# Interleaving the first two projection groups (retention Q and K) unit by unit, with the input loads, operand splits, ring slots and Q rotation rescheduled to match

A Trainium2 kernel in raw Bass, reviewed for correctness before it was run.

## The reference

~~~python
import math
import jax
import jax.numpy as jnp
from jax import lax
import numpy as np
D_MODEL = 2048
BATCH = 1
SEQ = 256
DEPTH = 1
RET_QK_DIM = 128
RET_V_DIM = 256
RET_HEADS = D_MODEL // RET_V_DIM
RET_QK_WIDTH = RET_HEADS * RET_QK_DIM
RET_WIDTH = RET_HEADS * RET_V_DIM
CHUNK = 128
DIFF_HEAD_DIM = 128
DIFF_V_DIM = 2 * DIFF_HEAD_DIM
DIFF_HEADS = D_MODEL // DIFF_V_DIM
DIFF_QK_WIDTH = DIFF_HEADS * 2 * DIFF_HEAD_DIM
DIFF_WIDTH = DIFF_HEADS * DIFF_V_DIM
Q_BLOCK = 128
ROPE_THETA = 10000.0
NORM_EPS = 1e-6
SUBLN_EPS = 1e-5
SPLIT_SIZES = (RET_QK_WIDTH, RET_QK_WIDTH, RET_WIDTH, RET_WIDTH,
               DIFF_QK_WIDTH, DIFF_QK_WIDTH, DIFF_WIDTH, DIFF_WIDTH,
               D_MODEL, D_MODEL)
SPLIT_POINTS = tuple(int(v) for v in np.cumsum(SPLIT_SIZES)[:-1])
IN_WIDTH = int(sum(SPLIT_SIZES))
kernel_name = 'hybrid_retention_diffattn_gated_block'
def rmsnorm(x, w, eps):
    xf = x.astype(jnp.float32)
    y = xf * lax.rsqrt(jnp.mean(xf * xf, axis=-1, keepdims=True) + eps)
    if w is not None:
        y = y * w.astype(jnp.float32)
    return y.astype(x.dtype)
def rotary_tables(pos, inv_freq, dtype):
    ang = pos[:, None] * inv_freq[None, :]
    emb = jnp.concatenate([ang, ang], axis=-1)
    return jnp.cos(emb).astype(dtype)[:, None, :], jnp.sin(emb).astype(dtype)[:, None, :]
def rotate_half(x):
    x1, x2 = jnp.split(x, 2, axis=-1)
    return jnp.concatenate([-x2, x1], axis=-1)
def apply_rotary(x, cos, sin):
    return x * cos + rotate_half(x) * sin
def retention(q, k, v):
    b, s, h, dk = q.shape
    dv = v.shape[-1]
    n = s // CHUNK
    log_gamma = jnp.log1p(-jnp.exp2(-5.0 - jnp.arange(h, dtype=jnp.float32)))
    qc = q.reshape(b, n, CHUNK, h, dk)
    kc = k.reshape(b, n, CHUNK, h, dk)
    vc = v.reshape(b, n, CHUNK, h, dv)
    idx = jnp.arange(CHUNK, dtype=jnp.float32)
    rel = idx[:, None] - idx[None, :]
    decay_mask = jnp.where(rel >= 0.0,
                           jnp.exp(log_gamma[:, None, None] * jnp.maximum(rel, 0.0)[None]),
                           0.0)
    scores = jnp.einsum('bnqhd,bnkhd->bnhqk', qc, kc) * decay_mask
    o_intra = jnp.einsum('bnhqk,bnkhe->bnqhe', scores, vc)
    zeta = jnp.exp(log_gamma[None, :] * (CHUNK - 1.0 - idx)[:, None])
    kv = jnp.einsum('bnkhd,bnkhe->bnhde', kc, vc * zeta[:, :, None])
    chunk_decay = jnp.exp(log_gamma * CHUNK)[:, None, None]
    def step(state, kv_i):
        return state * chunk_decay + kv_i, state
    init = jnp.zeros((b, h, dk, dv), kv.dtype)
    _, prev = lax.scan(step, init, jnp.moveaxis(kv, 1, 0))
    prev = jnp.moveaxis(prev, 0, 1)
    xi = jnp.exp(log_gamma[None, :] * (idx + 1.0)[:, None])
    o_cross = jnp.einsum('bnqhd,bnhde->bnqhe', qc, prev) * xi[:, :, None]
    return (o_intra + o_cross).reshape(b, s, h, dv)
def diff_attention(q, k, v, lam):
    b, s, h, _, d = q.shape
    n = s // Q_BLOCK
    qb = (q * (d ** -0.5)).reshape(b, n, Q_BLOCK, h, 2, d)
    qb = jnp.moveaxis(qb, 1, 0)
    key_pos = jnp.arange(s)
    def block(args):
        q_blk, i = args
        q_pos = i * Q_BLOCK + jnp.arange(Q_BLOCK)
        scores = jnp.einsum('bqhcd,bkhcd->bhcqk', q_blk, k).astype(jnp.float32)
        causal = key_pos[None, :] <= q_pos[:, None]
        scores = jnp.where(causal, scores, -jnp.inf)
        probs = jax.nn.softmax(scores, axis=-1)
        attn = probs[:, :, 0] - lam * probs[:, :, 1]
        return jnp.einsum('bhqk,bkhe->bqhe', attn.astype(v.dtype), v)
    out = lax.map(block, (qb, jnp.arange(n)))
    return jnp.moveaxis(out, 0, 1).reshape(b, s, h, 2 * d)
def setup_inputs(seed: int = 0) -> dict:
    key = jax.random.key(seed)
    ks = jax.random.split(key, 12)
    f32 = jnp.float32
    x = jax.random.normal(ks[0], (BATCH, SEQ, D_MODEL), f32)
    norm_w = 1.0 + 0.02 * jax.random.normal(ks[1], (DEPTH, D_MODEL), f32)
    w_in = jax.random.normal(ks[2], (DEPTH, D_MODEL, IN_WIDTH), f32) * D_MODEL ** -0.5
    w_ret_up = jax.random.normal(ks[3], (DEPTH, RET_WIDTH, D_MODEL), f32) * RET_WIDTH ** -0.5
    w_diff_up = jax.random.normal(ks[4], (DEPTH, DIFF_WIDTH, D_MODEL), f32) * DIFF_WIDTH ** -0.5
    w_out = jax.random.normal(ks[5], (DEPTH, D_MODEL, D_MODEL), f32) * D_MODEL ** -0.5
    lambda_q1 = 0.1 * jax.random.normal(ks[6], (DEPTH, DIFF_HEAD_DIM), f32)
    lambda_k1 = 0.1 * jax.random.normal(ks[7], (DEPTH, DIFF_HEAD_DIM), f32)
    lambda_q2 = 0.1 * jax.random.normal(ks[8], (DEPTH, DIFF_HEAD_DIM), f32)
    lambda_k2 = 0.1 * jax.random.normal(ks[9], (DEPTH, DIFF_HEAD_DIM), f32)
    subln_w = 1.0 + 0.02 * jax.random.normal(ks[10], (DEPTH, DIFF_V_DIM), f32)
    final_norm_w = 1.0 + 0.02 * jax.random.normal(ks[11], (D_MODEL,), f32)
    return {'x': x, 'norm_w': norm_w, 'w_in': w_in, 'w_ret_up': w_ret_up,
            'w_diff_up': w_diff_up, 'w_out': w_out, 'lambda_q1': lambda_q1,
            'lambda_k1': lambda_k1, 'lambda_q2': lambda_q2, 'lambda_k2': lambda_k2,
            'subln_w': subln_w, 'final_norm_w': final_norm_w}
def reference(x, norm_w, w_in, w_ret_up, w_diff_up, w_out, lambda_q1, lambda_k1,
              lambda_q2, lambda_k2, subln_w, final_norm_w):
    b, s, _ = x.shape
    pos = jnp.arange(s, dtype=jnp.float32)
    ret_inv_freq = jnp.exp(-math.log(10000.0) * jnp.linspace(0.0, 1.0, RET_QK_DIM // 2, dtype=jnp.float32))
    rope_inv_freq = ROPE_THETA ** (-jnp.arange(0, DIFF_HEAD_DIM, 2, dtype=jnp.float32) / DIFF_HEAD_DIM)
    ret_cos, ret_sin = rotary_tables(pos, ret_inv_freq, x.dtype)
    rope_cos, rope_sin = rotary_tables(pos, rope_inv_freq, x.dtype)
    h = x
    for l in range(DEPTH):
        xn = rmsnorm(h, norm_w[l], NORM_EPS)
        proj = xn @ w_in[l]
        (rq, rk, rv, rz, dq, dk, dv, dz, g_ret, g_diff) = jnp.split(proj, SPLIT_POINTS, axis=-1)
        rq = apply_rotary(rq.reshape(b, s, RET_HEADS, RET_QK_DIM), ret_cos, ret_sin)
        rk = apply_rotary(rk.reshape(b, s, RET_HEADS, RET_QK_DIM) * (RET_QK_DIM ** -0.5), ret_cos, ret_sin)
        rv = rv.reshape(b, s, RET_HEADS, RET_V_DIM)
        o_ret = retention(rq, rk, rv).astype(h.dtype)
        o_ret = rmsnorm(o_ret, None, NORM_EPS).reshape(b, s, RET_WIDTH)
        o_ret = o_ret * jax.nn.silu(rz)
        dq = apply_rotary(dq.reshape(b, s, 2 * DIFF_HEADS, DIFF_HEAD_DIM), rope_cos, rope_sin)
        dk = apply_rotary(dk.reshape(b, s, 2 * DIFF_HEADS, DIFF_HEAD_DIM), rope_cos, rope_sin)
        dq = dq.reshape(b, s, DIFF_HEADS, 2, DIFF_HEAD_DIM)
        dk = dk.reshape(b, s, DIFF_HEADS, 2, DIFF_HEAD_DIM)
        dv = dv.reshape(b, s, DIFF_HEADS, DIFF_V_DIM)
        lam_init = 0.8 - 0.6 * math.exp(-0.3 * l)
        lam = (jnp.exp(jnp.sum(lambda_q1[l].astype(jnp.float32) * lambda_k1[l].astype(jnp.float32)))
               - jnp.exp(jnp.sum(lambda_q2[l].astype(jnp.float32) * lambda_k2[l].astype(jnp.float32)))
               + lam_init)
        o_diff = diff_attention(dq, dk, dv, lam).astype(h.dtype)
        o_diff = rmsnorm(o_diff, subln_w[l], SUBLN_EPS) * (1.0 - lam_init)
        o_diff = o_diff.reshape(b, s, DIFF_WIDTH) * jax.nn.silu(dz)
        mixed = (jax.nn.sigmoid(g_ret) * (o_ret @ w_ret_up[l])
                 + jax.nn.sigmoid(g_diff) * (o_diff @ w_diff_up[l]))
        h = h + mixed @ w_out[l]
    return rmsnorm(h, final_norm_w, NORM_EPS)
_drawn_inputs = setup_inputs
def setup_inputs(seed=0):
    import zlib
    import numpy as np
    out = dict(_drawn_inputs(seed))
    spreads = {}
    factors = {'norm_w': 3.48,
     'lambda_q1': 30.988,
     'lambda_q2': 4.15,
     'lambda_k2': 5.648,
     'subln_w': 22.432,
     'final_norm_w': 8.457,
     'lambda_k1': 2.671}
    for name, (base, spread) in spreads.items():
        noise = np.random.default_rng([zlib.crc32(name.encode()), seed]).standard_normal(out[name].shape)
        drawn = base * np.exp(spread * noise) if base else spread * noise
        out[name] = jnp.asarray(drawn.astype(out[name].dtype))
    for name, factor in factors.items():
        out[name] = (out[name] * factor).astype(out[name].dtype)
    return out
~~~

## The kernel before

This version passed the check below.

Parts that the change does not touch are left out, as marked.

~~~python
from contextlib import ExitStack
import numpy as np
import concourse.bass as bass
from concourse import mybir
P = 128
F32 = mybir.dt.float32
F32R = mybir.dt.float32r
ALU = mybir.AluOpType
ACT = mybir.ActivationFunctionType
AX_X = mybir.AxisListType.X
TOKENS, D = 256, 2048
BLOCKS = TOKENS // P
KT = D // P
COLS = 512
KU = 2
UNITS = KT // KU
RING = 4
AHEAD = 3
GROUPS_D = D // COLS
QK = 128
V = 256
HEADS = D // V
QT = COLS // QK
RQ, RK, RV, RZ = 0, 1024, 2048, 4096
DQ, DK, DV, DZ = 6144, 8192, 10240, 12288
G_RET, G_DIFF = 14336, 16384
LAM_INIT = 0.2
NORM_EPS, SUBLN_EPS = 1e-6, 1e-5
MOST_NEGATIVE = -3.4028234663852886e38
RET_ITS, RET_G = 2, 8
UP_ITS, UP_G = 2, 2
DIFF_ITS, DIFF_G = 4, 5
U_RET = 0
U_UP = U_RET + RET_ITS * RET_G * UNITS
U_DIFF = U_UP + UP_ITS * UP_G * UNITS
U_TAIL = U_DIFF + DIFF_ITS * DIFF_G * UNITS
U_OUT = U_TAIL + GROUPS_D * UNITS
U_END = U_OUT + GROUPS_D * UNITS
X_HALVES = 2
X_NORM_STEPS = 3
FIRST = UNITS - AHEAD
SQUARE = 32
STRIPS = P // SQUARE
TURN = 16 * STRIPS
WARM_UPS = 20
TURN_LAG = AHEAD + RING + 1
def weight_groups():
    for it in range(RET_ITS):
        for first, step in ((RQ, COLS), (RK, COLS), (RZ, 2 * COLS), (RZ + COLS, 2 * COLS), (RV, 2 * COLS),
                            (RV + COLS, 2 * COLS), (G_RET, 2 * COLS), (G_RET + COLS, 2 * COLS)):
            yield "in", it * step + first
    for j in range(GROUPS_D):
        yield "ret_up", j * COLS
    for it in range(DIFF_ITS):
        for first in (DQ, DK, DZ, DV, G_DIFF):
            yield "in", it * COLS + first
    for name in ("diff_up", "out"):
        for j in range(GROUPS_D):
            yield name, j * COLS
def ret_uses(it, j):
    return it * 4 + (1 + j)
def up_uses(it, j):
    return it + (9 + j)
def diff_uses_low(it, j):
    return it * 2 + (11 + j)
def diff_uses_high(it, j):
    return it * 4 + (9 + j)
def ret_turns(it, j):
    return it * 4 + j
def diff_turns(it, j):
    return RET_ITS * 4 + it * 4 + j
def tail_turns(j):
    return RET_ITS * 4 + DIFF_ITS * 4 + j
def tail_uses_low(j):
    return 19 + j
def tail_banks(g):
    return 2 - 2 * (g % 2)
def diff_fills_67(it, j):
    return it * 3 + (9 + j)
def build(nc, x, x_t, norm_w, w_in, w_ret_up, w_diff_up, w_out, lambda_q1, lambda_k1, lambda_q2,
          lambda_k2, subln_w, final_norm_w, rope, decay, causal, out):
# ... lines 82 to 84 left out
    with ExitStack() as ctx:
        def sb(name, shape, dt=F32):
            return ctx.enter_context(nc.sbuf_tensor(name, shape, dt))
        def sem(name):
            return ctx.enter_context(nc.semaphore(name))
# ... lines 90 to 138 left out
        bank = [ctx.enter_context(nc.psum_tensor(f"bank{b}", [P, COLS], F32)) for b in range(8)]
# ... lines 140 to 179 left out
        attn_ready = sem("attn_ready")
        squares_ready = [sem("squares_ready0"), sem("squares_ready1")]
        turned = [sem("turned0"), sem("turned1")]
        ot_lo_ready = sem("ot_lo_ready")
# ... lines 184 to 194 left out
        def scores_t(m):
            return probs[:, m * 3 * P:(m + 1) * 3 * P]
        def attn_of(a):
            return v_sb[:, a, COLS:COLS + 3 * P]
        def attn_t(a):
            return zs[:, a, COLS:COLS + 3 * P]
        def attn_keys(a, x):
            return attn_t(a).rearrange("p (t x) -> p t x", x=3)[:, :, x]
        def mixed_t(half):
            both = rot[:, :, :].rearrange("p b (t m) -> p m b t", m=QT)
            return both[:, 2 * half:2 * half + 2, :, :]
        def tokens_of(t, m, b0, b1):
            return t[:, b0 * P:b1 * P, m]
        def load_x_t(eng, j, pairs):
            ks = slice(KU * j, KU * (j + pairs))
            eng.dma_start(xt_raw[:, ks, :], x_t[:, ks, :]).then_inc(xt_landed[j], 16)
        def load_rope(eng, kinds, landed):
            eng.dma_start(rope_sb[:, kinds, :, :], rope[kinds].rearrange("s (b p) c -> p s b c", p=P)) \
               .then_inc(landed, 16)
        block = ctx.enter_context(nc.Block())
        @block.sync
        def _(sp):
            def load_unit(w, n, u, col):
                s = u % RING
                sp.wait_ge(units_split, 2 * (n + 1))
                if n == 0:
                    sp.dma_start(xt_raw[:, 0, :], x_t[:, 0, :]).then_inc(first_x_landed, 16)
                    sp.dma_start(raw[:, s, 0, :], w[:, 0, col:col + COLS]).then_inc(half_landed, 16)
                    sp.dma_start(xt_raw[:, 1:KU, :], x_t[:, 1:KU, :]).then_inc(xt_landed[0], 16)
                    sp.dma_start(raw[:, s, 1:KU, :], w[:, 1:KU, col:col + COLS]).then_inc(raw_landed[s], 16)
                else:
                    sp.dma_start(raw[:, s, :, :], w[:, u * KU:(u + 1) * KU, col:col + COLS]) \
                      .then_inc(raw_landed[s], 16)
            def turn(slot, event, dst, size):
                sp.wait_ge(squares_ready[slot], event + 1)
                for i in range(STRIPS):
                    rows = slice(i * SQUARE, (i + 1) * SQUARE)
                    sp.dma_start(dst[:, i, :], squares_t[rows, slot, 0:STRIPS * size].rearrange("c (j e) -> c j e", j=STRIPS)) \
                      .then_inc(turned[slot], 16)
            def turn_qk(t, b, event):
                turn(b, event, t[:, b * P:(b + 1) * P, :].rearrange("p (i r) m -> p i (r m)", i=STRIPS), QT * SQUARE)
            def turn_head(m, event, head):
                if head >= 2:
                    sp.wait_ge(ot_lo_ready, head - 1)
                turn(m % 2, event, rot[:, m % 2, :].rearrange("p (i e) -> p i e", i=STRIPS), P)
            def turn_attn(a, event):
                turn(a, event, attn_t(a).rearrange("p (i e) -> p i e", i=STRIPS), 3 * SQUARE)
            def turn_mixed(j, b):
                if j:
                    sp.wait_ge(mt_lo_ready, 2 * j)
                turn(b, tail_turns(j), rot[:, b, :].rearrange("p (i e) -> p i e", i=STRIPS), P)
            for g, (name, col) in enumerate(weight_groups()):
                for u in range(UNITS):
                    n = g * UNITS + u
                    behind = n - TURN_LAG
                    if U_RET <= behind < U_UP:
                        it, s = (behind - U_RET) // (RET_G * UNITS), (behind - U_RET) % (RET_G * UNITS)
                        if s in (10, 11):
                            turn_qk(qT, s - 10, ret_turns(it, 0))
                        if s in (16, 17):
                            turn_qk(kT, s - 16, ret_turns(it, 1))
                        if s in (45, 46, 53, 54):
                            m = {45: 0, 46: 1, 53: 2, 54: 3}[s]
                            turn_head(m, ret_turns(it, 2 + m // 2), it * 4 + m)
                    if U_DIFF <= behind < U_TAIL:
                        it, s = (behind - U_DIFF) // (DIFF_G * UNITS), (behind - U_DIFF) % (DIFF_G * UNITS)
                        if s in (8, 9):
                            turn_qk(qT, s - 8, diff_turns(it, 0))
                        if s in (16, 17):
                            turn_qk(kT, s - 16, diff_turns(it, 1))
                        if s in (26, 28):
                            turn_attn((s - 26) // 2, diff_turns(it, 2))
                        if s in (36, 37):
                            turn_head(s - 36, diff_turns(it, 3), it * 2 + (HEADS + s - 36))
                    if U_TAIL <= behind < U_OUT + UNITS:
                        j, u_behind = (behind - U_TAIL) // UNITS - 1, (behind - U_TAIL) % UNITS
                        if j >= 0 and u_behind == 1:
                            for b in range(BLOCKS):
                                turn_mixed(j, b)
                    if n in (1, 2, 3):
                        load_x_t(sp, n, 1)
                    if n in (4, 5):
                        load_x_t(sp, 2 * n - 4, 2)
                    load_unit(weight[name], n, u, col)
                    if n in (7, 8):
                        b = n - 7
                        sp.dma_start(gate[:, b, :], x[b * P:(b + 1) * P, :]).then_inc(x_landed, 16)
                    if n == 9:
                        load_rope(sp, slice(0, 1), rope_landed[0])
                    if n == 33:
                        load_rope(sp, slice(1, 3), rope_landed[1])
                    if n == 14:
                        sp.dma_start(decay_sb[:], decay).then_inc(decay_landed, 16)
                    if n == 34:
                        sp.dma_start(sub08[:, :], subln_w.broadcast_to([P, V])).then_inc(tables_landed, 16)
                        sp.dma_start(causal_sb[:], causal).then_inc(tables_landed, 16)
                    if n == 35:
                        sp.dma_start(lam_a[0:1, :], lambda_q1).then_inc(lambda_landed, 16)
                        sp.dma_start(lam_a[1:2, :], lambda_q2).then_inc(lambda_landed, 16)
                        sp.dma_start(lam_b[0:1, :], lambda_k1).then_inc(lambda_landed, 16)
                        sp.dma_start(lam_b[1:2, :], lambda_k2).then_inc(lambda_landed, 16)
            for b in range(BLOCKS):
                for i in range(GROUPS_D // 2):
                    for y_ready in (y_even, y_odd):
                        c = 2 * i + (y_ready is y_odd)
                        sp.wait_ge(y_ready, b * (GROUPS_D // 2) + i + 1)
                        cols = slice(c * COLS, (c + 1) * COLS)
                        sp.dma_start(out[b * P:(b + 1) * P, cols], mixed[:, b, cols]).then_inc(stored, 16)
            sp.wait_ge(stored, 16 * BLOCKS * GROUPS_D)
        @block.gpsimd
        def _(pool):
# ... lines 306 to 357 left out
        def _(act):
            act.dma_start(norm_col[:, :], norm_w).then_inc(norm_w_landed, 16)
            act.wait_ge(pool_consts_ready, 3)
            act.activation(warm[:, :], minus_half[:, :], ACT.Sigmoid)
            def split_hi(n, u):
                s = u % RING
                act.wait_ge(units_done, n + 1)
                act.wait_ge(raw_landed[s], (n - s) * 4 + 16)
                act.activation(w_hi[:, s, :, :], raw[:, s, :, :], ACT.Copy).then_inc(hi_ready, 1)
            def group_done(n_last):
                act.wait_ge(units_done, n_last + (RING + 1))
            def sigmoid_z(n_last, banks, half):
                group_done(n_last)
# ... lines 371 to 374 left out
            def read_v(n_last, banks, half):
                group_done(n_last)
                for b in range(BLOCKS):
                    act.activation(v_sb[:, b, half * COLS:(half + 1) * COLS], bank[banks + b][:, :], ACT.Copy,
                                   scale=x_rstd[:, b:b + 1]) \
                       .then_inc(drained[banks + b], 1)
            def sigmoid_gate(n_last, banks, dst, col):
                group_done(n_last)
                for b in range(BLOCKS):
                    act.activation(dst[:, b, col:col + COLS], bank[banks + b][:, :], ACT.Sigmoid,
                                   scale=x_rstd[:, b:b + 1]) \
                       .then_inc(drained[banks + b], 1)
            def squares(m, fills):
# ... lines 388 to 391 left out
                last.then_inc(squares_done, 1)
            def read_ot_hi(m, head, event):
                act.wait_ge(turned[m % 2], TURN * (event + 1))
                act.activation(ot_hi[:, head * 2:head * 2 + 2, :].rearrange("p k (b t) -> p (k b) t", b=BLOCKS),
                               rot[:, m % 2, :].rearrange("p (t k) -> p k t", t=P), ACT.Copy) \
                   .then_inc(ot_hi_ready, 1)
            def xt_hi_tile(k):
                act.activation(xt_hi[:, k, :], xt_raw[:, k, :], ACT.Copy, scale=norm_col[:, k:k + 1]) \
                   .then_inc(xt_hi_ready, 1)
            def square_x(b):
                act.wait_ge(x_landed, 16 * (b + 1))
                for h in range(X_HALVES):
                    part = gate[:, b, h * (D // X_HALVES):(h + 1) * (D // X_HALVES)]
                    last = act.activation(part, part, ACT.Square, accum_out=x_part[:, h, b:b + 1])
                last.then_inc(x_squared, 1)
            act.wait_ge(norm_w_landed, 16)
            act.wait_ge(first_x_landed, 16)
            xt_hi_tile(0)
            act.wait_ge(half_landed, 16)
            act.activation(w_hi[:, 0, 0, :], raw[:, 0, 0, :], ACT.Copy).then_inc(half_hi_ready, 1)
            act.wait_ge(xt_landed[0], 16)
            for k in range(1, KU):
                xt_hi_tile(k)
            act.wait_ge(raw_landed[0], 16)
            act.activation(w_hi[:, 0, 1:KU, :], raw[:, 0, 1:KU, :], ACT.Copy).then_inc(hi_ready, 1)
            for j in range(1, UNITS):
                act.wait_ge(xt_landed[xt_chunk(j)], 16)
                for k in range(KU * j, KU * (j + 1)):
                    xt_hi_tile(k)
                split_hi(j, j)
            for it in range(RET_ITS):
                n0 = it * (RET_G * UNITS) + U_RET
                for s in range(FIRST, FIRST + RET_G * UNITS):
                    if s == RET_G * UNITS:
                        sigmoid_gate(n0 + 63, 2, mixed, it * (2 * COLS) + COLS)
                    split_hi(n0 + (s + AHEAD), (s + AHEAD) % UNITS)
                    if it == 0 and s in (6, 7):
                        square_x(s - 6)
                    if s == 24:
                        act.wait_ge(x_norm_step, X_NORM_STEPS)
                        sigmoid_z(n0 + 23, 0, 0)
                    if s == 32:
                        sigmoid_z(n0 + 31, 2, 1)
                    if s == 40:
                        read_v(n0 + 39, 0, 0)
                    if s in (44, 52):
                        for m in range(2 * (s // 52), 2 * (s // 52) + 2):
                            squares(m, ret_uses(it, 2 + m // 2))
                    if s in (49, 50):
                        read_ot_hi(s - 49, it * 4 + (s - 49), ret_turns(it, 2))
                    if s == 48:
                        read_v(n0 + 47, 2, 1)
                    if s in (57, 58):
                        read_ot_hi(s - 55, it * 4 + (s - 55), ret_turns(it, 3))
                    if s == 56:
                        sigmoid_gate(n0 + 55, 0, mixed, it * (2 * COLS))
            act.wait_ge(lam_step, 1)
            act.activation(lam_dot[:, 1:2], lam_dot[:, 0:1], ACT.Exp).then_inc(lam_step, 1)
            for it in range(UP_ITS):
                n0 = it * (UP_G * UNITS) + U_UP
                for s in range(FIRST, FIRST + UP_G * UNITS):
                    split_hi(n0 + (s + AHEAD), (s + AHEAD) % UNITS)
            for it in range(DIFF_ITS):
                n0 = it * (DIFF_G * UNITS) + U_DIFF
                for s in range(FIRST, FIRST + DIFF_G * UNITS):
                    if s == DIFF_G * UNITS:
                        sigmoid_gate(n0 + 39, 0, gate, it * COLS)
                    split_hi(n0 + (s + AHEAD), (s + AHEAD) % UNITS)
                    if s == DIFF_G * UNITS + 1:
                        for a in range(2):
                            read_ot_hi(a, it * 2 + a, diff_turns(it, 3))
                    if s in (24, 26):
                        a = (s - 24) // 2
                        act.wait_ge(neg_max_ready, it * 2 + (a + 1))
                        for j, (c0, c1) in enumerate(((0, 256), (256, 512), (512, 640), (640, 768))):
                            p = probs[:, a * 6 * P + c0:a * 6 * P + c1]
                            last = act.activation(p, p, ACT.Exp, bias=neg_max[:, a, j:j + 1],
# ... lines 469 to 489 left out
            for s in range(FIRST, 2 * GROUPS_D * UNITS):
                if U_TAIL + s + AHEAD < U_END:
                    split_hi(U_TAIL + s + AHEAD, (s + AHEAD) % UNITS)
                g, u = s // UNITS, s % UNITS
                if 1 <= g <= GROUPS_D and u == 4:
                    read_mt_hi(g - 1, 0)
                    read_mt_hi(g - 1, 1)
                if g == GROUPS_D and u == 5:
                    act.wait_ge(mixed_ready, 2 * GROUPS_D)
                    act.dma_start(gate[:, :, :], x.rearrange("(b p) n -> p b n", p=P)).then_inc(x_again, 16)
                    act.dma_start(zs[:, :, :].rearrange("p b n -> p (b n)"), final_norm_w.rearrange("(a n) -> a n", a=1).broadcast_to([P, D])) \
                       .then_inc(x_again, 16)
                if g > GROUPS_D and u == 1:
                    for b in range(BLOCKS):
                        square_h(g - GROUPS_D - 1, b)
            for b in range(BLOCKS):
                square_h(GROUPS_D - 1, b)
                act.wait_ge(h_weighted, 2 * (GROUPS_D - 1) + b + 1)
                act.wait_ge(h_norm_step, 3 * b + 3)
                for c in (1, 3):
# ... lines 510 to 512 left out
        def _(dve):
            dve.sem_inc(units_split, 2 * RING)
            for b in range(8):
                dve.sem_inc(drained[b], 1)
            def split_lo(n, u):
                s = u % RING
                dve.wait_ge(hi_ready, n + 1)
                dve.tensor_tensor(w_lo[:, s, :, :], raw[:, s, :, :], w_hi[:, s, :, :].bitcast(F32), ALU.subtract) \
                   .then_inc(units_split, 2)
            def group_done(n_last):
                dve.wait_ge(units_done, n_last + (RING + 1))
            def turn_squares(slot, event, src, size):
                if event:
                    dve.wait_ge(turned[slot], TURN * event)
                dve.transpose(squares_t[:, slot, 0:STRIPS * size].rearrange("p (j c n) -> p j n c", j=STRIPS, c=SQUARE),
                              src.rearrange("p (n c j) -> p j n c", c=SQUARE, j=STRIPS)).then_inc(squares_ready[slot], 1)
            def rotate(kind, r, banks, uses, b, event):
                if b == 1:
                    dve.wait_ge(squares_ready[0], event + 1)
                src = bank[banks + b]
                cos = rope_sb[:, kind, b, 0:64].unsqueeze(1).broadcast_to([P, 2 * QT, 64])
                sin = rope_sb[:, kind, b, 64:192].rearrange("p (s d) -> p s d", s=2).unsqueeze(1) \
                    .broadcast_to([P, QT, 2, 64])
                dve.tensor_tensor(rot[:, 0, :].rearrange("p (g d) -> p g d", d=64),
                                  src[:, :].rearrange("p (g d) -> p g d", d=64), cos, ALU.mult) \
                   .then_inc(rot_parts, 1)
                dve.tensor_tensor(rot[:, 1, :].rearrange("p (m s d) -> p m s d", s=2, d=64),
                                  src[:, :].rearrange("p (m s d) -> p m s d", s=2, d=64)[:, :, ::-1, :],
                                  sin, ALU.mult).then_inc(drained[banks + b], 1)
                dve.wait_ge(rot_parts, r + 1)
                dve.wait_ge(drained[banks + b], uses + 1)
                dve.tensor_tensor(rot[:, 0, :], rot[:, 0, :], rot[:, 1, :], ALU.add).then_inc(rot_ready, 1)
                dve.wait_ge(rot_ready, r + 1)
                turn_squares(b, event, rot[:, 0, :], P)
            def gate_z(count, banks, half):
                for b in range(BLOCKS):
                    z = zs[:, b, half * COLS:(half + 1) * COLS]
                    dve.wait_ge(z_sigmoid, count + (b + 1))
                    dve.scalar_tensor_tensor(out=z, in0=z, scalar=x_rstd[:, b:b + 1], in1=bank[banks + b][:, :],
                                             op0=ALU.mult, op1=ALU.mult).then_inc(drained[banks + b], 1)
            def norm_head(m, head, zcol, uses, event):
                src = bank[6 + m % 2]
                dve.wait_ge(rstd_ready, head + 1)
# ... lines 556 to 561 left out
                dve.wait_ge(drained[6 + m % 2], uses + 1)
                turn_squares(m % 2, event, normed[:, m % 2, :, :, :].rearrange("p e b t -> p (e b t)"), P)
            def read_ot_lo(m, head, count):
                dve.wait_ge(ot_hi_ready, count + 1)
# ... lines 566 to 571 left out
            dve.memset(lam_sign[0:1, :], -1.0).then_inc(lam_sign_step, 1)
            def xt_lo_tile(k):
                dve.wait_ge(xt_hi_ready, k + 1)
                dve.scalar_tensor_tensor(out=xt_lo[:, k, :], in0=xt_raw[:, k, :], scalar=norm_col[:, k:k + 1],
                                         in1=xt_hi[:, k, :].bitcast(F32), op0=ALU.mult, op1=ALU.subtract) \
                   .then_inc(xt_lo_ready, 1)
            xt_lo_tile(0)
            dve.wait_ge(half_hi_ready, 1)
            dve.tensor_tensor(w_lo[:, 0, 0, :], raw[:, 0, 0, :], w_hi[:, 0, 0, :].bitcast(F32), ALU.subtract) \
               .then_inc(units_split, 1)
            for k in range(1, KU):
                xt_lo_tile(k)
            dve.wait_ge(hi_ready, 1)
            dve.tensor_tensor(w_lo[:, 0, 1:KU, :], raw[:, 0, 1:KU, :], w_hi[:, 0, 1:KU, :].bitcast(F32), ALU.subtract) \
               .then_inc(units_split, 1)
            for j in range(1, UNITS):
                for k in range(KU * j, KU * (j + 1)):
                    xt_lo_tile(k)
                split_lo(j, j)
            for it in range(RET_ITS):
                n0 = it * (RET_G * UNITS) + U_RET
                for s in range(FIRST, FIRST + RET_G * UNITS):
                    split_lo(n0 + (s + AHEAD), (s + AHEAD) % UNITS)
                    if s == 10:
                        dve.wait_ge(rope_ready, BLOCKS)
                    if s in (10, 11):
                        group_done(n0 + 7)
                        rotate(0, it * 4 + (s - 10), 0, ret_uses(it, 0), s - 10, ret_turns(it, 0))
                    if s in (16, 17):
                        group_done(n0 + 15)
                        rotate(0, it * 4 + (s - 14), 2, ret_uses(it, 0), s - 16, ret_turns(it, 1))
                    for m in {25: (0, 1), 28: (2, 3)}.get(s, ()):
                        if m == 0:
                            dve.wait_ge(decay_landed, 16)
                        src = bank[6 + m % 2]
                        dve.wait_ge(filled[6 + m % 2], ret_uses(it, m // 2) + 1)
                        head = decay_sb[:, it * 4 + m, :]
                        dve.tensor_tensor(scores_t(m)[:, 0:2 * P], src[:, 0:2 * P], head, ALU.mult)
                        dve.tensor_tensor(scores_t(m)[:, 2 * P:3 * P], src[:, 2 * P:3 * P], head[:, 0:P], ALU.mult) \
                           .then_inc(drained[6 + m % 2], 1)
# ... lines 612 to 615 left out
                    if s in (45, 46, 53, 54):
                        m = {45: 0, 46: 1, 53: 2, 54: 3}[s]
                        if s in (45, 53):
                            for b in range(BLOCKS):
                                dve.wait_ge(drained[2 * (m // 2) + b], ret_uses(it, 1) + 1)
                        norm_head(m, it * 4 + m, m * V, ret_uses(it, 2 + m // 2), ret_turns(it, 2 + m // 2))
                    if s in (50, 51, 58, 59):
                        m = {50: 0, 51: 1, 58: 2, 59: 3}[s]
# ... lines 624 to 629 left out
            dve.tensor_scalar(sub08[:, :], sub08[:, :], 1.0 - LAM_INIT, None, ALU.mult).then_inc(sub_ready, 1)
            def merge_ret(n_last, banks, col):
                group_done(n_last)
                for b in range(BLOCKS):
                    part = mixed[:, b, col:col + COLS]
                    dve.tensor_tensor(part, part, bank[banks + b][:, :], ALU.mult).then_inc(drained[banks + b], 1)
            for it in range(UP_ITS):
# ... lines 637 to 724 left out
            def add_residual(j, b):
                cols = slice(j * COLS, (j + 1) * COLS)
                bk = tail_banks(j) + b
                dve.tensor_tensor(gate[:, b, cols], gate[:, b, cols], bank[bk][:, :], ALU.add).then_inc(h_ready, 1)
                dve.wait_ge(h_ready, 2 * j + b + 1)
                dve.sem_inc(drained[bk], 1)
            for s in range(FIRST, 2 * GROUPS_D * UNITS):
# ... lines 732 to 734 left out
                if 1 <= g <= GROUPS_D:
# ... lines 736 to 739 left out
                    if u == 4:
                        read_mt_lo(g - 1, 0)
                        read_mt_lo(g - 1, 1)
                if g > GROUPS_D and u == 0:
                    dve.wait_ge(x_again, 32)
                    group_done(U_TAIL + g * UNITS - 1)
                    for b in range(BLOCKS):
                        add_residual(g - GROUPS_D - 1, b)
            j = GROUPS_D - 1
            cols = slice(j * COLS, (j + 1) * COLS)
            final_w = zs[:, :, :].rearrange("p b n -> p (b n)")
            for b in range(BLOCKS):
                dve.wait_ge(filled[tail_banks(j) + b], 2)
                add_residual(j, b)
                if b == 0:
# ... lines 755 to 764 left out
                    y = mixed[:, b, c * COLS:(c + 1) * COLS]
                    dve.tensor_scalar(y, y, h_rstd[:, b:b + 1], None, ALU.mult).then_inc(y_even, 1)
        @block.tensor
        def _(pe):
            pe.sem_inc(units_done, RING)
            for b in range(8):
                pe.sem_inc(filled[b], 1)
            def start_group(banks, uses):
                for b in range(BLOCKS):
                    pe.wait_ge(drained[banks + b], uses)
            def unit(n, u, banks, left_hi, left_lo):
                for kk in range(KU):
                    if n < UNITS:
                        pe.wait_ge(xt_lo_ready, KU * n + kk + 1)
                    if kk == 0 or u == 0:
                        pe.wait_ge(units_split, 2 * n + (2 * RING + (1 if u == 0 and kk == 0 else 2)))
                    for b in range(BLOCKS):
                        mm = three_passes(u, kk, banks + b, b, left_hi, left_lo)
                mm.then_inc(units_done, 1)
            def three_passes(u, kk, bk, b, left_hi, left_lo):
                s, k = u % RING, u * KU + kk
                hi, lo = left_hi[:, k, b * P:(b + 1) * P], left_lo[:, k, b * P:(b + 1) * P]
                pe.matmul(bank[bk][:, :], hi, w_hi[:, s, kk, :], start=k == 0, stop=False)
                pe.matmul(bank[bk][:, :], hi, w_lo[:, s, kk, :], start=False, stop=False)
                return pe.matmul(bank[bk][:, :], lo, w_hi[:, s, kk, :], start=False, stop=k == KT - 1)
            def weights_by_v(dst, v_col, q0k0, q1k0, q1k1):
                v0, v1 = v_sb[:, 0, v_col:v_col + V], v_sb[:, 1, v_col:v_col + V]
                pe.matmul(dst[:, 0:V], q0k0, v0, start=True, stop=True)
                pe.matmul(dst[:, V:2 * V], q1k0, v0, start=True, stop=False)
                return pe.matmul(dst[:, V:2 * V], q1k1, v1, start=False, stop=True)
            pe.wait_ge(ident_ready, 2)
            for i in range(WARM_UPS):
                pe.transpose(bank[7][:, 0:P], ident[:, :], ident[:, :])
            for it in range(RET_ITS):
                n0 = it * (RET_G * UNITS) + U_RET
                for s in range(RET_G * UNITS):
                    g, u = s // UNITS, s % UNITS
                    if u == 0:
                        start_group(2 * (g % 2), ret_uses(it, g // 2))
                    unit(n0 + s, u, 2 * (g % 2), xt_hi, xt_lo)
                    if s in (24, 27):
                        for m in range(2 * (s // 27), 2 * (s // 27) + 2):
                            for b in range(BLOCKS):
                                pe.wait_ge(turned[b], TURN * (ret_turns(it, 1) + 1))
                            pe.wait_ge(drained[6 + m % 2], ret_uses(it, m // 2))
                            dst = bank[6 + m % 2]
                            pe.matmul(dst[:, 0:2 * P], tokens_of(kT, m, 0, 1), tokens_of(qT, m, 0, 2), start=True, stop=True)
                            pe.matmul(dst[:, 2 * P:3 * P], tokens_of(kT, m, 1, 2), tokens_of(qT, m, 1, 2), start=True, stop=True) \
                              .then_inc(filled[6 + m % 2], 1)
                    if s in (43, 51):
                        for m in range(2 * (s // 51), 2 * (s // 51) + 2):
                            for b in range(BLOCKS):
                                pe.wait_ge(drained[2 * (m // 2) + b], ret_uses(it, 3))
                            pe.wait_ge(drained[6 + m % 2], ret_uses(it, 2 + m // 2))
                            st = scores_t(m)
                            weights_by_v(bank[6 + m % 2], m * V, st[:, 0:P], st[:, P:2 * P], st[:, 2 * P:3 * P]) \
# ... lines 821 to 832 left out
            for it in range(DIFF_ITS):
                n0 = it * (DIFF_G * UNITS) + U_DIFF
                for s in range(DIFF_G * UNITS):
# ... lines 836 to 840 left out
                    if s in (22, 24):
# ... lines 842 to 845 left out
                        for c in range(2):
                            mm = pe.matmul(bank[6][:, c * 2 * P:(c + 1) * 2 * P], tokens_of(qT, 2 * a + c, 1, 2),
                                           tokens_of(kT, 2 * a + c, 0, 2), start=True, stop=True)
                        mm.then_inc(filled[6], 1)
                        for c in range(2):
                            mm = pe.matmul(bank[7][:, c * P:(c + 1) * P], tokens_of(qT, 2 * a + c, 0, 1),
                                           tokens_of(kT, 2 * a + c, 0, 1), start=True, stop=True)
                        mm.then_inc(filled[7], 1)
                    if s == 34:
                        for a in range(2):
# ... lines 856 to 859 left out
                            weights_by_v(bank[6 + a], a * V, attn_keys(a, 2), attn_keys(a, 0), attn_keys(a, 1)) \
                                .then_inc(filled[6 + a], 1)
            for s in range(2 * GROUPS_D * UNITS - RING):
                g, u = s // UNITS, s % UNITS
                banks = tail_banks(g)
                if u == 0:
                    start_group(banks, tail_uses_low(g // 2))
                if g == 0 and u in (0, 6):
                    pe.wait_ge(ot_lo_ready, 2 * HEADS - 2 + 2 * (u // 6))
                if g == GROUPS_D and u in (0, 6):
                    pe.wait_ge(mt_lo_ready, 2 * GROUPS_D - 2 + 2 * (u // 6))
                if g < GROUPS_D:
                    unit(U_TAIL + s, u, banks, ot_hi, ot_lo)
                else:
                    unit(U_TAIL + s, u, banks, xt_hi, xt_lo)
            for b in range(BLOCKS):
                for u in range(UNITS - RING, UNITS):
                    if b == 0:
                        pe.wait_ge(units_split, 2 * (U_END - UNITS + u + (RING + 1)))
                    for kk in range(KU):
                        mm = three_passes(u, kk, tail_banks(GROUPS_D - 1) + b, b, xt_hi, xt_lo)
                mm.then_inc(filled[tail_banks(GROUPS_D - 1) + b], 1)
def xt_chunk(j):
    return j if j < 4 else j - j % 2
def shape_constants():
    f = np.float32
    pos = np.arange(TOKENS, dtype=f)
    half = QK // 2
    inv_ret = np.exp(f(-np.log(10000.0)) * np.linspace(0.0, 1.0, half, dtype=f)).astype(f)
    inv_rope = (f(10000.0) ** (-np.arange(0, QK, 2, dtype=f) / f(QK))).astype(f)
    rope = np.empty((3, TOKENS, 3 * half), f)
    for i, (inv, scale) in enumerate(((inv_ret, 1.0), (inv_rope, QK ** -0.5), (inv_rope, 1.0))):
        angle = (pos[:, None] * inv[None, :]).astype(f).astype(np.float64)
        rope[i] = np.concatenate([np.cos(angle), -np.sin(angle), np.sin(angle)], axis=1) * scale
# ... lines 894 to 898 left out
    causal[:, P:] = np.where(np.arange(P)[None, :] <= np.arange(P)[:, None], 0.0, MOST_NEGATIVE)
    return {"rope": rope, "decay": decay, "causal": causal}
_INS = ["x", "x_t", "norm_w", "w_in", "w_ret_up", "w_diff_up", "w_out", "lambda_q1", "lambda_k1", "lambda_q2",
        "lambda_k2", "subln_w", "final_norm_w"]
def kernel(**inputs):
# ... lines 904 to 908 left out
    for name in _INS:
        a = np.ascontiguousarray(x_by_k if name == "x_t" else inputs[name])
        if name in ("x", "w_in", "w_ret_up", "w_diff_up", "w_out"):
            a = a.reshape(a.shape[1:])
# ... lines 913 to 916 left out
    args = [nc.dram_tensor(f"{n}_dram", a.shape, mybir.dt.from_np(a.dtype), kind="ExternalInput").ap()
            for n, a in arrays.items()]
    out = nc.dram_tensor("out_dram", (TOKENS, D), F32, kind="ExternalOutput").ap()
# ... lines 920 to 923 left out
~~~

## The change

The kernel's opening is bound by loads: each unit of the first projection group needs both a slice of weights and a slice of transposed x. The change alternates units of the retention Q and K groups for the first half of K, so each x pair serves two weight units before the next is needed. It then finishes Q and then K. Ring slots now follow the global unit number, the x, rope and decay loads move later, and Q's rotation in the first pass moves from step 10 to step 12. An extra wait in `rotate` keeps the shared scratch safe now that the Q and K rotations lie closer together.

~~~diff
--- before.py
+++ after.py
@@ -38,13 +38,25 @@
 U_END = U_OUT + GROUPS_D * UNITS
 X_HALVES = 2
 X_NORM_STEPS = 3
 FIRST = UNITS - AHEAD
+ROTATE_Q = (12, 10)
 SQUARE = 32
 STRIPS = P // SQUARE
 TURN = 16 * STRIPS
 WARM_UPS = 20
 TURN_LAG = AHEAD + RING + 1
+def pair_order():
+    for u in range(UNITS // 2):
+        for g in range(2):
+            yield g, u
+    for g in range(2):
+        for u in range(UNITS // 2, UNITS):
+            yield g, u
+PAIR = tuple(pair_order())
+X_PAIR_AT = {PAIR.index((0, j)): j for j in range(UNITS)}
+def unit_at(n):
+    return PAIR[n] if n < 2 * UNITS else (n // UNITS, n % UNITS)
 def weight_groups():
     for it in range(RET_ITS):
         for first, step in ((RQ, COLS), (RK, COLS), (RZ, 2 * COLS), (RZ + COLS, 2 * COLS), (RV, 2 * COLS),
                             (RV + COLS, 2 * COLS), (G_RET, 2 * COLS), (G_RET + COLS, 2 * COLS)):
@@ -214,9 +226,9 @@
         block = ctx.enter_context(nc.Block())
         @block.sync
         def _(sp):
             def load_unit(w, n, u, col):
-                s = u % RING
+                s = n % RING
                 sp.wait_ge(units_split, 2 * (n + 1))
                 if n == 0:
                     sp.dma_start(xt_raw[:, 0, :], x_t[:, 0, :]).then_inc(first_x_landed, 16)
                     sp.dma_start(raw[:, s, 0, :], w[:, 0, col:col + COLS]).then_inc(half_landed, 16)
@@ -242,16 +254,18 @@
             def turn_mixed(j, b):
                 if j:
                     sp.wait_ge(mt_lo_ready, 2 * j)
                 turn(b, tail_turns(j), rot[:, b, :].rearrange("p (i e) -> p i e", i=STRIPS), P)
-            for g, (name, col) in enumerate(weight_groups()):
-                for u in range(UNITS):
-                    n = g * UNITS + u
+            groups = tuple(weight_groups())
+            for turn_of in range(len(groups)):
+                for n in range(turn_of * UNITS, (turn_of + 1) * UNITS):
+                    g, u = unit_at(n)
+                    name, col = groups[g]
                     behind = n - TURN_LAG
                     if U_RET <= behind < U_UP:
                         it, s = (behind - U_RET) // (RET_G * UNITS), (behind - U_RET) % (RET_G * UNITS)
-                        if s in (10, 11):
-                            turn_qk(qT, s - 10, ret_turns(it, 0))
+                        if s in (ROTATE_Q[it], ROTATE_Q[it] + 1):
+                            turn_qk(qT, s - ROTATE_Q[it], ret_turns(it, 0))
                         if s in (16, 17):
                             turn_qk(kT, s - 16, ret_turns(it, 1))
                         if s in (45, 46, 53, 54):
                             m = {45: 0, 46: 1, 53: 2, 54: 3}[s]
@@ -270,21 +284,21 @@
                         j, u_behind = (behind - U_TAIL) // UNITS - 1, (behind - U_TAIL) % UNITS
                         if j >= 0 and u_behind == 1:
                             for b in range(BLOCKS):
                                 turn_mixed(j, b)
-                    if n in (1, 2, 3):
-                        load_x_t(sp, n, 1)
-                    if n in (4, 5):
-                        load_x_t(sp, 2 * n - 4, 2)
+                    if n in (2, 4, 6):
+                        load_x_t(sp, n // 2, 1)
+                    if n in (7, 9):
+                        load_x_t(sp, n - 3, 2)
                     load_unit(weight[name], n, u, col)
-                    if n in (7, 8):
-                        b = n - 7
+                    if n in (10, 11):
+                        b = n - 10
                         sp.dma_start(gate[:, b, :], x[b * P:(b + 1) * P, :]).then_inc(x_landed, 16)
-                    if n == 9:
+                    if n == 12:
                         load_rope(sp, slice(0, 1), rope_landed[0])
                     if n == 33:
                         load_rope(sp, slice(1, 3), rope_landed[1])
-                    if n == 14:
+                    if n == 15:
                         sp.dma_start(decay_sb[:], decay).then_inc(decay_landed, 16)
                     if n == 34:
                         sp.dma_start(sub08[:, :], subln_w.broadcast_to([P, V])).then_inc(tables_landed, 16)
                         sp.dma_start(causal_sb[:], causal).then_inc(tables_landed, 16)
@@ -413,21 +427,26 @@
             for k in range(1, KU):
                 xt_hi_tile(k)
             act.wait_ge(raw_landed[0], 16)
             act.activation(w_hi[:, 0, 1:KU, :], raw[:, 0, 1:KU, :], ACT.Copy).then_inc(hi_ready, 1)
-            for j in range(1, UNITS):
+            def xt_hi_pair(j):
                 act.wait_ge(xt_landed[xt_chunk(j)], 16)
                 for k in range(KU * j, KU * (j + 1)):
                     xt_hi_tile(k)
-                split_hi(j, j)
+            for n in range(1, UNITS):
+                if n in X_PAIR_AT:
+                    xt_hi_pair(X_PAIR_AT[n])
+                split_hi(n, n)
             for it in range(RET_ITS):
                 n0 = it * (RET_G * UNITS) + U_RET
                 for s in range(FIRST, FIRST + RET_G * UNITS):
                     if s == RET_G * UNITS:
                         sigmoid_gate(n0 + 63, 2, mixed, it * (2 * COLS) + COLS)
+                    if n0 + (s + AHEAD) in X_PAIR_AT:
+                        xt_hi_pair(X_PAIR_AT[n0 + (s + AHEAD)])
                     split_hi(n0 + (s + AHEAD), (s + AHEAD) % UNITS)
-                    if it == 0 and s in (6, 7):
-                        square_x(s - 6)
+                    if it == 0 and s in (9, 10):
+                        square_x(s - 9)
                     if s == 24:
                         act.wait_ge(x_norm_step, X_NORM_STEPS)
                         sigmoid_z(n0 + 23, 0, 0)
                     if s == 32:
@@ -528,8 +547,10 @@
                               src.rearrange("p (n c j) -> p j n c", c=SQUARE, j=STRIPS)).then_inc(squares_ready[slot], 1)
             def rotate(kind, r, banks, uses, b, event):
                 if b == 1:
                     dve.wait_ge(squares_ready[0], event + 1)
+                elif event:
+                    dve.wait_ge(squares_ready[1], event)
                 src = bank[banks + b]
                 cos = rope_sb[:, kind, b, 0:64].unsqueeze(1).broadcast_to([P, 2 * QT, 64])
                 sin = rope_sb[:, kind, b, 64:192].rearrange("p (s d) -> p s d", s=2).unsqueeze(1) \
                     .broadcast_to([P, QT, 2, 64])
@@ -583,21 +604,26 @@
                 xt_lo_tile(k)
             dve.wait_ge(hi_ready, 1)
             dve.tensor_tensor(w_lo[:, 0, 1:KU, :], raw[:, 0, 1:KU, :], w_hi[:, 0, 1:KU, :].bitcast(F32), ALU.subtract) \
                .then_inc(units_split, 1)
-            for j in range(1, UNITS):
-                for k in range(KU * j, KU * (j + 1)):
-                    xt_lo_tile(k)
-                split_lo(j, j)
+            for n in range(1, UNITS):
+                if n in X_PAIR_AT:
+                    for k in range(KU * X_PAIR_AT[n], KU * (X_PAIR_AT[n] + 1)):
+                        xt_lo_tile(k)
+                split_lo(n, n)
             for it in range(RET_ITS):
                 n0 = it * (RET_G * UNITS) + U_RET
+                q0 = ROTATE_Q[it]
                 for s in range(FIRST, FIRST + RET_G * UNITS):
+                    if n0 + (s + AHEAD) in X_PAIR_AT:
+                        for k in range(KU * X_PAIR_AT[n0 + (s + AHEAD)], KU * (X_PAIR_AT[n0 + (s + AHEAD)] + 1)):
+                            xt_lo_tile(k)
                     split_lo(n0 + (s + AHEAD), (s + AHEAD) % UNITS)
-                    if s == 10:
+                    if s == q0:
                         dve.wait_ge(rope_ready, BLOCKS)
-                    if s in (10, 11):
-                        group_done(n0 + 7)
-                        rotate(0, it * 4 + (s - 10), 0, ret_uses(it, 0), s - 10, ret_turns(it, 0))
+                    if s in (q0, q0 + 1):
+                        group_done(n0 + q0 - 1 if it == 0 else n0 + 7)
+                        rotate(0, it * 4 + (s - q0), 0, ret_uses(it, 0), s - q0, ret_turns(it, 0))
                     if s in (16, 17):
                         group_done(n0 + 15)
                         rotate(0, it * 4 + (s - 14), 2, ret_uses(it, 0), s - 16, ret_turns(it, 1))
                     for m in {25: (0, 1), 28: (2, 3)}.get(s, ()):
@@ -773,17 +799,17 @@
                 for b in range(BLOCKS):
                     pe.wait_ge(drained[banks + b], uses)
             def unit(n, u, banks, left_hi, left_lo):
                 for kk in range(KU):
-                    if n < UNITS:
-                        pe.wait_ge(xt_lo_ready, KU * n + kk + 1)
+                    if n in X_PAIR_AT:
+                        pe.wait_ge(xt_lo_ready, KU * u + kk + 1)
                     if kk == 0 or u == 0:
                         pe.wait_ge(units_split, 2 * n + (2 * RING + (1 if u == 0 and kk == 0 else 2)))
                     for b in range(BLOCKS):
-                        mm = three_passes(u, kk, banks + b, b, left_hi, left_lo)
+                        mm = three_passes(n % RING, u, kk, banks + b, b, left_hi, left_lo)
                 mm.then_inc(units_done, 1)
-            def three_passes(u, kk, bk, b, left_hi, left_lo):
-                s, k = u % RING, u * KU + kk
+            def three_passes(s, u, kk, bk, b, left_hi, left_lo):
+                k = u * KU + kk
                 hi, lo = left_hi[:, k, b * P:(b + 1) * P], left_lo[:, k, b * P:(b + 1) * P]
                 pe.matmul(bank[bk][:, :], hi, w_hi[:, s, kk, :], start=k == 0, stop=False)
                 pe.matmul(bank[bk][:, :], hi, w_lo[:, s, kk, :], start=False, stop=False)
                 return pe.matmul(bank[bk][:, :], lo, w_hi[:, s, kk, :], start=False, stop=k == KT - 1)
@@ -797,9 +823,9 @@
                 pe.transpose(bank[7][:, 0:P], ident[:, :], ident[:, :])
             for it in range(RET_ITS):
                 n0 = it * (RET_G * UNITS) + U_RET
                 for s in range(RET_G * UNITS):
-                    g, u = s // UNITS, s % UNITS
+                    g, u = unit_at(s) if it == 0 else (s // UNITS, s % UNITS)
                     if u == 0:
                         start_group(2 * (g % 2), ret_uses(it, g // 2))
                     unit(n0 + s, u, 2 * (g % 2), xt_hi, xt_lo)
                     if s in (24, 27):
@@ -876,9 +902,9 @@
                 for u in range(UNITS - RING, UNITS):
                     if b == 0:
                         pe.wait_ge(units_split, 2 * (U_END - UNITS + u + (RING + 1)))
                     for kk in range(KU):
-                        mm = three_passes(u, kk, tail_banks(GROUPS_D - 1) + b, b, xt_hi, xt_lo)
+                        mm = three_passes(u % RING, u, kk, tail_banks(GROUPS_D - 1) + b, b, xt_hi, xt_lo)
                 mm.then_inc(filled[tail_banks(GROUPS_D - 1) + b], 1)
 def xt_chunk(j):
     return j if j < 4 else j - j % 2
 def shape_constants():
~~~

## The check

The check is the build for the chip, then a run in the instruction-level simulator with its race detector on. The run must end, and the outputs must be finite and agree with the reference within bounds. The ways it can end:

A. it passes
B. a data race: two accesses to the same memory (SBUF, PSUM or DRAM) that nothing orders, a PSUM bank conflict among them
C. a semaphore race: a wait that different increments can meet, or an increment or clear that is not ordered with a wait and can change what the wait sees
D. deadlock or hang: instructions wait on each other for ever, whether the build finds the cycle, the simulator stops, or the run times out
E. NaN or inf turns up in an output or on the way
F. wrong values: finite, but they differ from the reference by more than the check allows
G. a read of memory that was never written or still holds another tile's data, or an access out of bounds
H. the build refuses the kernel: no space, an operand or instruction that the hardware rules do not allow, or a check of the builder such as low-precision accumulation
I. the chip stops the program with an error

## The review, before the run

**Unit order.** With `UNITS` = 8, `PAIR` is (0,0),(1,0),(0,1),(1,1),(0,2),(1,2),(0,3),(1,3), then (0,4..7), then (1,4..7). `X_PAIR_AT` is {0:0, 2:1, 4:2, 6:3, 8:4, 9:5, 10:6, 11:7}. SP and PE both take g and u from `unit_at`, so weights and x slices agree.

**Ring slots.** SP uses `n % RING` and PE passes `n % RING`. ACT and DVE pass `n` or `(s + AHEAD) % UNITS` and reduce it mod 4. Every `n0` is a multiple of 8, so all four agree. Load n waits for `2 * (n + 1)` with 8 preset, so unit n-4 is split first. `split_hi` waits `units_done >= n + 1` with 4 preset, so PE has finished n-4. The tail's `u % RING` also matches.

**The half-unit wait.** Unit n=1 now has u=0, so PE waits `units_split >= 11` at kk=0. Unit 0 leaves the count at 10 and `split_lo(1)` adds 2 at once. The wait is therefore met only when unit 1 is whole.

**x operands.**
- Pairs 1, 2 and 3 load at n=2, 4, 6. Pairs 4-5 load at n=7 and pairs 6-7 at n=9, each before its first use at 2, 4, 6, 8 and 10.
- `xt_chunk` still maps 5 to 4 and 7 to 6.
- ACT and DVE cover 2, 4, 6 in the opening loop and 8..11 at s=5..8 of the first pass. With n0=64 no key matches.
- PE waits `KU * u + kk + 1` on first use. Units 1, 3, 5, 7 and 12..15 reuse pairs already waited for on the same queue.

**PSUM.** Q accumulates in banks 0-1 and K in banks 2-3. The two open groups never share a bank, so `start=k == 0` in one cannot clear the other's bits. Q ends at n=11, and `group_done(n0 + q0 - 1)` waits for 16 = 4 + 12 units. K ends at n=15, as its unchanged wait assumes. Group 2 starts at s=16 and waits `drained[0..1] >= 2`, which the Q rotation supplies.

**Scratch in `rotate` (least trusted).** Q's second transpose of `rot[:, 0, :]` now follows `split_lo(16)`. K's `group_done(15)` only proves `split_lo(15)`, so the old indirect ordering is gone. The new `dve.wait_ge(squares_ready[1], event)` restores it. Each event adds one to each slot: K of pass 0 needs 1, Q of pass 1 needs 4, and the first diff rotation needs 8 = 2 × 4. Each increment precedes its wait in DVE order. `rot[:, 1, :]` is covered by the `rot_ready` wait, and `squares_t` by `turned >= TURN * event`.

**Deadlock.**
- DVE at s=12 waits for `rope_ready`. That presumably needs the rope load (n=12, units 0..8 split) and `square_x(1)` on ACT after `split_hi(13)` (units 0..9 done). Neither needs DVE past s=12.
- SP turns Q at n=20 and 21, waiting for squares made at DVE s=12 and 13.
- DVE's K rotation at s=16 waits for the turn issued before load 20. SP gets there once units 0..15 are split.
- At s=17, turn 21 needs only units 0..16 split. No cycle closes.

**Late loads.** The gate loads of x at n=10 and 11, used at s=9 and 10, keep the same distance as the old 7/8 and 6/7, so `x_landed` is shared exactly as before. The decay load at n=15 follows the split of units 0..11, by which point every `xt_raw` read is over, even if storage is shared in the omitted allocations. Rope at n=12 is only a concern if it shares storage with `xt_raw`. The old position (n=9, before all pairs were consumed) argues against that.

**Shapes and numerics.** Both `three_passes` calls shown have the new argument. Each bank still receives its products in the same k order, so values should be unchanged. No new dtype or operand form appears.

Chances: A 92%, B 3%, C 1%, D 2%, E 0.3%, F 0.7%, G 0.5%, H 0.4%, I 0.1%.

Forecast: A

## The result

The version passed the check. It also gave the right result on a Trainium2 chip.

## An earlier try

An earlier version of this change failed with a data race:

~~~text
RaceCondition: Single-core race (core 0)
WRITE(rot) without proper synchronization with prior op READ(rot) which is DVE instruction #44, but this WRITE is only synchronized with DVE instructions through #43.
Prior Instruction I-2824 : DVE StreamTranspose wait:S[rot_ready]>=2 out=[dt.float32@squares_t_set+512:[[1024, 128], [128, 4], [1, 4], [4, 32]]] in=[dt.float32@rot_set:[[1024, 128], [1, 4], [4, 128]]]  update:S[squares_ready1]++1
Current Instruction I-2832 : DVE TensorTensor wait:S[units_done]>=20 out=[dt.float32@rot_set:[[1024, 128], [1, 512]]] in=[dt.float32@bank2_set:[[512, 128], [1, 512]], dt.float32@rope_sb_set:[[1152, 128], [0, 8], [1, 64]]] op=AluOpType.mult  update:S[rot_parts]++1
~~~

From that version to this one:

~~~diff
--- before.py
+++ after.py
@@ -542,18 +542,20 @@
                 dve.wait_ge(units_done, n_last + (RING + 1))
             def turn_squares(slot, event, src, size):
                 if event:
                     dve.wait_ge(turned[slot], TURN * event)
                 dve.transpose(squares_t[:, slot, 0:STRIPS * size].rearrange("p (j c n) -> p j n c", j=STRIPS, c=SQUARE),
                               src.rearrange("p (n c j) -> p j n c", c=SQUARE, j=STRIPS)).then_inc(squares_ready[slot], 1)
             def rotate(kind, r, banks, uses, b, event):
                 if b == 1:
                     dve.wait_ge(squares_ready[0], event + 1)
+                elif event:
+                    dve.wait_ge(squares_ready[1], event)
                 src = bank[banks + b]
                 cos = rope_sb[:, kind, b, 0:64].unsqueeze(1).broadcast_to([P, 2 * QT, 64])
                 sin = rope_sb[:, kind, b, 64:192].rearrange("p (s d) -> p s d", s=2).unsqueeze(1) \
                     .broadcast_to([P, QT, 2, 64])
                 dve.tensor_tensor(rot[:, 0, :].rearrange("p (g d) -> p g d", d=64),
                                   src[:, :].rearrange("p (g d) -> p g d", d=64), cos, ALU.mult) \
                    .then_inc(rot_parts, 1)
                 dve.tensor_tensor(rot[:, 1, :].rearrange("p (m s d) -> p m s d", s=2, d=64),
                                   src[:, :].rearrange("p (m s d) -> p m s d", s=2, d=64)[:, :, ::-1, :],
~~~

## Which parts matter

Each of these was run through the same check:

- the change without its part at lines 218 to 253 (from `s = u % RING`) of the kernel before: gave wrong values ("output 0 (1, 256, 2048): relative error 5.467e-02 (under 2e-2 is asked for); farthest at (0, 68, 1454): -10.930086135864258 for -8.624902725219727")
- the change without its part at lines 532 to 778 (from `src = bank[banks + b]`) of the kernel before: failed with a data race ("PsumBankConflict: PSUM bank conflict (core 0): DVE READ(bank0) and the earlier PE WRITE(bank0) both use PSUM bank 0, partitions 0-31, and nothing orders them: the earlier instruction is PE instruction #161 and engine DVE is only synchronized with PE instructions through #140. Two engines may not access one 2048-byte PSUM bank within the same 32-partition quadrant at the same time, reads included and whether or not their bytes overlap (here partitions 0-127 on PE and 0-127 on DVE): the bank is one single-ported RAM per partition and the hardware does not ")

## Why

**Scratch `rot` between Q and K.** This is the riskiest place, and the earlier try decides it. Its race names a DVE transpose that waits `rot_ready` >= 2 and reads `rot` into slot 1. That is the second Q rotation (r = 1, b = 1). The racing write waits `units_done` >= 20, which is `group_done(n0 + 15)` of the first pass, and reads bank2, so it is K's rotation with b = 0.

Before the change, Q's second transpose ran at s=11, before `split_lo(15)` at s=12. PE's unit 15 needs that split, so `group_done(n0 + 15)` also ordered the transpose. With `ROTATE_Q = (12, 10)` the transpose runs at s=13, after `split_lo(16)`, and PE's unit 15 proves nothing about it.

`dve.wait_ge(squares_ready[1], event)` supplies the missing order. K of pass 0 has event 1 and waits for the single slot-1 increment that this transpose makes. That line and its `elif event:` are the only difference from the failing try. The b = 1 case already waits on `squares_ready[0]`, and for event 0 the printed code shows no earlier user of the scratch.

**Banks 0-1 against Q's rotation.** Under `PAIR`, Q's last unit is n=11. In the first pass `group_done(n0 + q0 - 1 if it == 0 else n0 + 7)` therefore waits for 16, which is 4 preset plus 12 units.

The run without the DVE part went back to rotating at s=10 behind `group_done(n0 + 7)`, and bank0 conflicted. Suppose PE instructions are numbered from 1 over 20 warm-ups and 12 matmuls per unit. Then #161 is the last bank0 write of unit 11 and #140 ends unit 9. Unit 9 is what DVE learns at s=10 from `split_lo(13)`, because ACT's `split_hi(13)` waited for `units_done` >= 14.

That part also held the x order, the new scratch wait and PE's x wait. The run shows only its first failure.

**Weight order and ring slots.** SP takes `g, u = unit_at(n)` and PE takes the same pair through `unit_at(s)`. The run without the SP part gave wrong values (5.467e-02). In the old order n = 8g + u, so `u % RING` equals `n % RING`, and slots cannot explain that run. The likely cause is content: at n=1 SP would load Q's unit 1 while PE multiplies it as K's unit 0.

Keeping `u % RING` under the new order would be another slip. Units n=0 and n=1 both have u=0 and would share slot 0, while ACT and DVE expect slots 0 and 1. Not run.

**Two open accumulation groups.** Q uses banks 0-1 and K banks 2-3. The PSUM page of the Trainium skill says a starting matmul clears the written-bits of its own bank only. `start=k == 0` in one group therefore leaves the other group's sums alone.

**x operands.** `X_PAIR_AT` maps n = 0, 2, 4, 6, 8..11 to pairs 0..7. PE keys on it, and so do ACT and DVE after pair 0, which has its own code. SP's loads at n = 2, 4, 6, 7, 9 precede each first use.

**Turns.** SP's first-pass Q turns move with `ROTATE_Q[it]` to n=20 and 21. K's transpose at s=16 waits for `turned[0]` >= 64, the turn issued before load 20. SP reaches it once units 0..15 are split, so no cycle closes.

**Not settled.** No run isolates the later x, rope and decay loads or PE's rewritten x wait. The `rope_ready` producer is left out of the text. Whether the new wait is needed in pass 1 or in the diff passes is not run. No timing is shown, so any gain in speed is unproven.

## On a chip

The chip result was right, but a simulator pass alone leaves real DMA completion timing open. The two x loads share `x_landed`, as before the change. Speed is not shown by anything above.

## The review in hindsight

The forecast was right. The deciding step was "K's `group_done(15)` only proves `split_lo(15)`, so the old indirect ordering is gone." The review then tied `dve.wait_ge(squares_ready[1], event)` to that gap by counting events. The earlier try raced at exactly this pair of accesses. Its report of synchronisation only through #43, one short of the transpose, also agrees with the review's line that `rot[:, 1, :]` is covered by the `rot_ready` wait.

The count of 16 = 4 + 12 for `group_done(n0 + q0 - 1)` is right but was not tested by itself. The run with the DVE part reverted, where bank0 conflicted, also moved the rotation back to s=10; at s=12 `split_lo(15)` already follows `units_done` >= 16 through ACT's `split_hi(15)`. The claim that weights and x slices agree through `unit_at` fits the wrong values seen when SP's part was reverted.

One passage is thinner than it looks. "`x_landed` is shared exactly as before" closes that point by likeness to the old code, not by asking whether a wait for 16 can be met by the other load's increments. No run above shows harm from it.

## What to carry to other kernels

When a step moves later in one engine's stream, look for orderings that held only because a later instruction of that stream was awaited elsewhere. Here moving the rotation two steps put its transpose behind the split that another engine's progress proved, and in the earlier try, without the new wait, the reuse of the scratch raced. When a work order is interleaved, recount each "group done" wait from the new last unit, and check that the engine that loads and the engine that multiplies take their order from the same function.
